# A change to a kernel

A Trainium2 kernel in raw Bass. Each change is traced through the code before it is run; then its result is given, and at the end why.

## The inputs

From the reference program:

~~~python
D_MODEL = 1024
BATCH = 1
SEQ = 256
DEPTH = 2
CHUNK = 64
N_META = 16
N_PAD = CHUNK - N_META
N_MIXERS = 2
RMS_EPS = 1e-6
L2_EPS = 1e-6
GDN_QK_HEADS = 8
GDN_V_HEADS = 16
GDN_HEAD_DIM = 128
GDN_CONV = 4
GDN_KEY_DIM = GDN_QK_HEADS * GDN_HEAD_DIM
GDN_VAL_DIM = GDN_V_HEADS * GDN_HEAD_DIM
GDN_QKV_DIM = 2 * GDN_KEY_DIM + GDN_VAL_DIM
GDN_IN = GDN_QKV_DIM + GDN_VAL_DIM + 2 * GDN_V_HEADS
ML_HEADS = 4
ML_QK_DIM = 128
ML_V_DIM = 256
ML_GATE_CAP = 15.0
ML_QK_TOT = ML_HEADS * ML_QK_DIM
ML_V_TOT = ML_HEADS * ML_V_DIM
ML_IN = 2 * ML_QK_TOT + 2 * ML_V_TOT + 2 * ML_HEADS
FFN_DIM = 2816
FFN_CONV = 3
N_GDN_LAYERS = (DEPTH + 1) // 2
N_ML_LAYERS = DEPTH // 2
MEM_LEN = 256
POOL_GROUPS = 4
POOL_WINDOWS = (2, 4, 8, 16)
POOL_WIDTH = D_MODEL // 2
POOL_GC = POOL_WIDTH // POOL_GROUPS
N_HEADS = 8
HEAD_DIM = 64
ATTN_WIDTH = N_HEADS * HEAD_DIM
IDX_HEADS = 8
IDX_DIM = 64
TOPK_MAX = 256
Q_BLOCK = 128
ATTN_SCALE = HEAD_DIM ** -0.5
MEM_HEADS = 4
MEM_HEAD_DIM = 128
def setup_inputs(seed=0):
    out = dict(first_inputs(seed))
    for name, value in second_inputs(seed + 1).items():
        if name != "x":
            out[name + "_2"] = value
    return out
def setup_inputs(seed=0):
    import zlib
    import numpy as np
    out = dict(_drawn_inputs(seed))
    spreads = {}
    factors = {'ffn_conv_b': 3.852,
     'norm_g_2': 7.088,
     'pool_scale_2': 8.0,
     'mem_norm_g_2': 8.0,
     'rel_bias_2': 2.898}
    for name, (base, spread) in spreads.items():
        noise = np.random.default_rng([zlib.crc32(name.encode()), seed]).standard_normal(out[name].shape)
        drawn = base * np.exp(spread * noise) if base else spread * noise
        out[name] = __import__('jax').numpy.asarray(drawn.astype(out[name].dtype))
    for name, factor in factors.items():
        out[name] = (out[name] * factor).astype(out[name].dtype)
    return out
~~~

## The kernel

This version passes the check below. Parts that the changes do not touch are left out, as marked.

~~~python
from contextlib import ExitStack
import numpy as np
import concourse.bass as bass
from concourse import mybir
F32 = mybir.dt.float32
F32R = mybir.dt.float32r
ALU = mybir.AluOpType
ACT = mybir.ActivationFunctionType
AX = mybir.AxisListType.X
D = 1024
KD = 8
T = 272
TT = [(0, 16), (16, 128), (144, 128)]
NF = 22
NEG = -1e30
MARK = -3e38
UNIT = 1024
SLAB = 2 * UNIT
NSLOT = 3
NSPLIT = 5
NUNIT = 412
AHEAD = 4
EPS = 1e-6
VEC = [("norm_w", 64), ("gconv", 128), ("fconv", 264), ("fb", 88), ("gnw", 1), ("mnw", 8), ("ng2", 16),
       ("mg2", 16), ("psc", 8), ("fg2", 8), ("alog", 16), ("dtb", 16), ("gb", 2), ("eps", 1), ("eps128", 1),
       ("one", 1), ("invc", 64)]
VOFF = {}
NV = 0
# ... lines 29 to 31 left out
LV = [1, 2, 4, 8, 16, 32, 64]
CST = [("ident", 128), ("U", 128), ("NM", T), ("lm", 128 * len(LV)), ("ones", 128), ("adm", 384)]
COFF = {}
NC_ = 0
# ... lines 36 to 38 left out
class Queues:
    def __init__(self, ctx, nc):
        self.names = ["pe", "act", "dve", "pool", "sp"]
        self.sem = {e: ctx.enter_context(nc.semaphore(f"s_{e}")) for e in self.names}
        self.count = {e: 0 for e in self.names}
        self.items = {e: [] for e in self.names}
        self.on_sig = []
    def put(self, e, fn, *waits, sig=True):
        need, todo = [], list(waits)
        while todo:
            w = todo.pop(0)
            if isinstance(w, tuple) and len(w) == 2 and isinstance(w[1], int):
                need.append(w)
            else:
                todo[:0] = w
        if sig:
            self.count[e] += 1
        self.items[e].append((need, fn, self.sem[e] if sig else None))
        return (self.sem[e], self.count[e])
    def now(self):
        return [(self.sem[e], self.count[e]) for e in ("pe", "act", "dve", "pool") if self.count[e]]
    def emit(self, e, eng):
        seen = {}
        for need, fn, sem in self.items[e]:
            for s, v in need:
                if seen.get(id(s), 0) < v:
                    eng.wait_ge(s, v)
                    seen[id(s)] = v
            ins = fn(eng)
            if sem is not None:
                ins.then_inc(sem, 1)
class Banks:
    def __init__(self, aps):
        self.aps, self.free, self.idle = aps, [[] for _ in aps], list(range(len(aps)))
    def get(self):
        i = self.idle.pop(0)
        return i, self.aps[i], self.free[i]
    def put(self, i, *toks):
        self.free[i] = list(toks)
        self.idle.append(i)
def build(nc, arr, dbg=None):
    plan = []
    with ExitStack() as ctx:
        q = Queues(ctx, nc)
        def sb(name, shape, dt=F32):
            return ctx.enter_context(nc.sbuf_tensor(name, shape, dt))
# ... lines 85 to 89 left out
        hsT = sb("hsT", [128, KD, T])
        aH = sb("aH", [128, KD, T], F32R)
        aL = sb("aL", [128, KD, T], F32R)
        mixT = sb("mixT", [128, KD, T])
# ... lines 94 to 98 left out
        ARENA = 22040
# ... lines 100 to 102 left out
        psum = [ctx.enter_context(nc.psum_tensor(f"ps{i}", [128, 512], F32)) for i in range(8)]
        st_banks = Banks(psum[0:1])
        fg = Banks(psum[1:3])
        bg = Banks(psum[3:8])
        s_ld = ctx.enter_context(nc.semaphore("s_ld"))
        s_x = ctx.enter_context(nc.semaphore("s_x"))
        s_out = ctx.enter_context(nc.semaphore("s_out"))
        s_rb = ctx.enter_context(nc.semaphore("s_rb"))
        s_mw = ctx.enter_context(nc.semaphore("s_mw"))
        s_ml = ctx.enter_context(nc.semaphore("s_ml"))
        s_r1 = ctx.enter_context(nc.semaphore("s_r1"))
        s_r2 = ctx.enter_context(nc.semaphore("s_r2"))
        s_mem = ctx.enter_context(nc.semaphore("s_mem"))
        s_slot = [ctx.enter_context(nc.semaphore(f"s_slot{i}")) for i in range(NSLOT)]
        s_dbg = ctx.enter_context(nc.semaphore("s_dbg"))
        ndbg = [0]
        top = [0]
        def reset(at=0):
            top[0] = at
        def al(*shape, r=False, at=None):
            n = 1
            for s in shape:
                n *= s
            o = top[0] if at is None else at
            v = (arenaR if r else arena)[:, o:o + n]
            if at is None:
                top[0] += n
            assert o + n <= ARENA, o + n
            if len(shape) == 2:
                v = v.rearrange("p (a b) -> p a b", a=shape[0])
            elif len(shape) == 3:
                v = v.rearrange("p (a b c) -> p a b c", a=shape[0], b=shape[1])
            return v
        def C(name, a=0, n=None):
            o = COFF[name] + a
            return cst[:, o:o + (n if n is not None else dict(CST)[name] - a)]
        def V(name, i, p=128, n=1):
            o = VOFF[name] + i
            return vec[0:p, o:o + n]
        ident, U, NM, ones = C("ident"), C("U"), C("NM"), C("ones")
        plan_at = {"u": -1, "col": UNIT}
        split_tok = []
        unit_end = {}
        modes = ["ad"]
        def split(u):
            s, n = u // 2, u % NSPLIT
            raw = ring[:, s % NSLOT, (u % 2) * UNIT:(u % 2 + 1) * UNIT]
            arrived = (s_slot[s % NSLOT], 16 * (s // NSLOT + 1))
            free = unit_end[u - NSPLIT] if u >= NSPLIT else []
            md = modes[u % len(modes)]
            eh, el = {"a": "act", "d": "dve"}[md[0]], {"d": "dve", "p": "pool"}[md[1]]
            th = cp(splitH[:, n, :], raw, arrived, free, e=eh)
            tl = tt(splitL[:, n, :], raw, splitH[:, n, :].bitcast(F32), ALU.subtract, th, e=el)
            split_tok.append([th, tl])
        def prefetch(u):
            while len(split_tok) < min(u + 1, NUNIT):
                split(len(split_tok))
        def take(n, key):
            if plan_at["col"] == UNIT:
                plan_at["u"] += 1
                plan_at["col"] = 0
                prefetch(plan_at["u"] + AHEAD - 1)
            u, c = plan_at["u"], plan_at["col"]
            if c >= UNIT // 2:
                prefetch(u + AHEAD)
            assert c + n <= UNIT
            plan_at["col"] += n
            plan.append((u // 2, (u % 2) * UNIT + c, n, key))
            x = u % NSPLIT
            return (splitH[:, x, c:c + n], splitL[:, x, c:c + n], split_tok[u] if c == 0 else [],
                    u if plan_at["col"] == UNIT else None)
        def mm(out, lhsT, rhs, start, stop, *w, sig=False):
            return q.put("pe", lambda e: e.matmul(out, lhsT, rhs, start=start, stop=stop), *w, sig=sig)
        def mm3(out, blk, x, start, stop, *w, sig=False, flip=False, last=True):
            h, l, tok, end = blk
            end = end if last else None
            pairs = [(h, x[0]), (h, x[1]), (l, x[0])]
            for n, (a, b) in enumerate(pairs):
                if flip:
                    a, b = b, a
                t = mm(out, a, b, start and n == 0, stop and n == 2, tok if n == 0 else [], list(w) if n == 0 else [],
                       sig=(sig or end is not None) and n == 2)
            if end is not None:
                unit_end[end] = t
            return t
        def mmf(out, lhs, rhs, start, stop, *w, sig=False):
            mm(out, lhs[0].bitcast(F32), rhs, start, False, *w)
            return mm(out, lhs[1].bitcast(F32), rhs, False, stop, sig=sig)
        def tr(out, in_, *w, sig=False):
            n = in_.shape[0]
            return q.put("pe", lambda e: e.transpose(out, in_, ident[0:n, 0:n]), *w, sig=sig)
        def act(out, in_, f, *w, bias=0.0, scale=1.0, accum=None):
            return q.put("act", lambda e: e.activation(out, in_, f, bias=bias, scale=scale, accum_out=accum), *w)
        def tt(out, a, b, op, *w, e="dve"):
            return q.put(e, lambda g: g.tensor_tensor(out, a, b, op), *w)
        def ts(out, a, s1, op0, *w, s2=None, op1=None):
            if op1 is None:
                return q.put("dve", lambda g: g.tensor_scalar(out, a, s1, None, op0), *w)
            return q.put("dve", lambda g: g.tensor_scalar(out, a, s1, s2, op0, op1), *w)
        def stt(out, a, s, b, op0, op1, *w):
            return q.put("dve", lambda g: g.scalar_tensor_tensor(out=out, in0=a, scalar=s, in1=b, op0=op0, op1=op1), *w)
        def cp(out, a, *w, e="dve"):
            if e == "act":
                return q.put("act", lambda g: g.activation(out, a, ACT.Copy), *w)
            return q.put(e, lambda g: g.tensor_copy(out, a), *w)
        def parts(hi, lo, src, *w, eh="act", el="dve"):
            th = cp(hi, src, *w, e=eh)
            return [th, tt(lo, src, hi.bitcast(F32), ALU.subtract, th, e=el)]
        def rcp(out, a, *w):
            return q.put("dve", lambda g: g.reciprocal(out, a), *w)
        def bc(ap, n):
            p, a = ap.shape
            return ap.unsqueeze(2).broadcast_to([p, a, n])
        def bcm(ap, n):
            p, a = ap.shape
            return ap.unsqueeze(1).broadcast_to([p, n, a])
        def dump(name, ap, *w):
            if dbg is None or name not in dbg:
                return
            shape = list(ap.shape)
            o = nc.dram_tensor("dbg_" + name, shape, F32, kind="ExternalOutput").ap()
            ndbg[0] += 1
            n = ndbg[0]
            q.put("pool", lambda e: e.dma_start(o, ap).then_inc(s_dbg, 16), q.now(), sig=False)
            for e in ("pe", "act", "dve", "pool"):
                q.put(e, lambda g: g.wait_ge(s_dbg, 16 * n), sig=False)
        gens = []
        def step():
            while gens:
                try:
                    next(gens[0])
                    return
                except StopIteration:
                    gens.pop(0)
        def drain():
            while gens:
                step()
        def dense(key, cols, K, rhs, n, w, evac, steps=1):
            at = [(x + 1) * K // steps - 1 for x in range(steps)]
            for m, c0 in enumerate(cols):
                i, b, free = fg.get()
                for k in range(K):
                    t = mm3(b[:, 0:n], take(128, (*key, k * 128, c0, 128)), rhs(k), k == 0, k == K - 1,
                            (w[k] if isinstance(w, dict) else w) if m == 0 else [], free if k == 0 else [], sig=k == K - 1)
                    if k == K - 1:
                        fg.put(i, *evac(m, b, t))
                    for _ in range(at.count(k)):
                        step()
        class Stats:
            def __init__(self, n, buf=None, w=()):
                self.n, self.k, self.late = n, 0, []
                self.buf, self.w = sq if buf is None else buf, list(w)
                self.i, self.b, self.free = st_banks.get()
            def square(self, ap, tok):
                k = self.k
                self.k += 1
                if k % 4 == 3:
                    t = tt(self.buf[:, k, 0:self.n], ap, ap, ALU.mult, tok, self.w, e="pool")
                else:
                    t = act(self.buf[:, k, 0:self.n], ap, ACT.Square, tok, self.w)
                self.late.append((k, t))
            def add(self, keep=0):
                while len(self.late) > keep:
                    k, t = self.late.pop(0)
                    self.t = mm(self.b[:, 0:self.n], ones, self.buf[:, k, 0:self.n], k == 0, k == KD - 1, t, self.free,
                                sig=k == KD - 1)
            def end(self):
                self.add()
                nst[0] += 1
                r = rsts[nst[0] % 2]
                t = act(ssr[:, 0:self.n], self.b[:, 0:self.n], ACT.Sqrt, self.t, rfree, bias=V("eps", 0), scale=1.0 / D)
                st_banks.put(self.i, t)
                t = rcp(r[:, 0:self.n], ssr[:, 0:self.n], t)
                rfree[:] = [t]
                return r[:, 0:self.n], t
        def norm_to(src, n, g, gi, stats, skip=0):
            r, t = stats.end()
            r = r[:, skip:skip + n]
            ta = {}
            for k in range(KD):
                t1 = stt(sq[:, k, 0:n], src[:, k, :], V(g, gi + k), r, ALU.mult, ALU.mult, t)
                ta[k] = parts(aH[:, k, 0:n], aL[:, k, 0:n], sq[:, k, 0:n], t1, el="pool" if k % 2 else "dve")
            return ta
        def both(h, l, n=T):
            return lambda k: (h[:, k, 0:n], l[:, k, 0:n])
        rhsA = both(aH, aL)
        def mix_out(key, K, rhs, w, steps=1):
            st = Stats(T)
            def evac(m, b, t):
                t = cp(mixT[:, m, :], b[:, 0:T], t)
                st.square(mixT[:, m, :], t)
                st.add(1)
                return [t]
            dense(key, [128 * m for m in range(KD)], K, rhs, T, w, evac, steps)
            return st
        def add_norm(g, gi, st):
            r, t = st.end()
            st2 = Stats(T)
            for k in range(KD):
                t1 = stt(mixT[:, k, :], mixT[:, k, :], V(g, gi + k), r, ALU.mult, ALU.mult, t)
                t1 = tt(hsT[:, k, :], hsT[:, k, :], mixT[:, k, :], ALU.add, t1)
                st2.square(hsT[:, k, :], t1)
                st2.add(1)
            return st2
        def narrow(key, c0, n, banks_, w):
            i, b, free = banks_.get()
            for k in range(KD):
                t = mm3(b[:, 0:w], take(128, (*key, "pad", k * 128, c0, n)), (aH[:, k, 0:w], aL[:, k, 0:w]), k == 0, k == KD - 1,
                        ta[k], free, sig=k == KD - 1)
            return i, b, t
        reset()
        xt = al(3, D)
        q.put("sp", lambda e: e.dma_start(xt[0:16, 0, :], arr["meta_tokens"]).then_inc(s_x, 16), sig=False)
        for c in (1, 2):
            src = arr["x"][0, (c - 1) * 128:c * 128, :]
            q.put("sp", lambda e, c=c, src=src: e.dma_start(xt[:, c, :], src).then_inc(s_x, 16), sig=False)
        q.put("sp", lambda e: e.dma_start(cst[:, :], arr["cst"]).then_inc(s_ld, 16), sig=False)
        q.put("sp", lambda e: e.dma_start(vec[:, :], arr["vec"]).then_inc(s_ld, 16), sig=False)
        LD, XL = (s_ld, 32), (s_x, 48)
        st = Stats(T)
        for k in range(KD):
            i, b, free = fg.get()
            for c, (o, P) in enumerate(TT):
                t = tr(b[:, o:o + P], xt[0:P, c, k * 128:(k + 1) * 128], LD, XL, free, sig=c == 2)
            t = cp(hsT[:, k, :], b[:, 0:T], t)
            fg.put(i, t)
            st.square(hsT[:, k, :], t)
            st.add(1)
        ta = norm_to(hsT[:, :, :], T, "norm_w", 0, st)
        reset()
        oT = al(16, T)
# ... lines 334 to 337 left out
        BETA, G_, NG, EG, NEG_EG, EKT, EGL = range(7)
        def GS(c, n, P, h=0, m=16):
            return gs[0:P, c, n * 16 + h:n * 16 + h + m]
# ... lines 341 to 348 left out
        def gates():
            i, b, t = narrow(("gdn_w_in", 0), 6144, 32, bg, T)
            t = cp(gT[0:32, :], b[0:32, 0:T], t)
            bg.put(i, t)
            te = act(nea, V("alog", 0, 128, 16), ACT.Exp)
            yield
            i, b, free = bg.get()
            for c, (o, P) in enumerate(TT):
                t2 = tr(b[0:P, c * 32:(c + 1) * 32], gT[0:32, o:o + P], t, free, sig=c == 2)
            yield
# ... lines 359 to 401 left out
        W = []
# ... lines 403 to 405 left out
        S = fsq[:, 1088:1600].rearrange("p (a b) -> p a b", a=4)
# ... lines 407 to 409 left out
        RB = [dict(zip(("vn", "vs", "oo", "rr"), first))] + \
# ... lines 411 to 417 left out
        def pump():
            while live:
                for _ in range(len(live)):
                    x = live.pop(0)
                    try:
                        idle = next(x)
                    except StopIteration:
                        break
                    live.append(x)
                    if not idle:
                        break
                yield
        def start(x):
            live.append(x)
            if not gens:
                gens.append(pump())
        def banks(n):
            while len(bg.idle) < n:
                yield True
# ... lines 437 to 450 left out
        def core(g, par, tin):
            qk = qkT[g % 3]
            Q, K = qk[:, 0:2, :], qk[:, 2:4, :]
# ... lines 454 to 718 left out
        for ph in range(5):
# ... lines 720 to 732 left out
            late = []
            def evac(m, b, t):
                for f in late:
                    f()
                late.clear()
                kind, x = tiles[m]
                if kind < 3:
                    if kind == 2:
                        while vtdone[0] < ph:
                            step()
                    dst = qkT[ph % 3][:, m, :] if m < 4 else vT[:, m - 4, :]
                    t1 = act(dst, b[:, 0:T], ACT.Copy, t, wait if m < 4 else list(vTfree), scale=V("gconv", 4 * x + 3))
                    for d in range(1, 4):
                        t1 = stt(dst[:, d:T], b[:, 0:T - d], V("gconv", 4 * x + 3 - d), dst[:, d:T], ALU.mult, ALU.add, t1)
                    tap[m] = t1
                    if m % 4 == 3:
                        full = qkT[ph % 3][:, :, :] if m == 3 else vT[:, :, :]
                        late.append(lambda: tq.append(act(full, full, ACT.Silu, [tap[n] for n in range(m - 3, m + 1)])))
                    return [t1]
                gz = x // 4
                if gz == 2:
                    while vtdone[0] < 4:
                        step()
                buf = vT if gz == 2 else szT
                tap[x] = cp(buf[:, x % 4, :], b[:, 0:T], t, list(vTfree) if gz == 2 else list(szfree), e="act" if x % 2 else "dve")
                if x % 4 == 3:
                    def gate():
                        t2 = act(buf[:, :, :], buf[:, :, :], ACT.Silu, [tap[n] for n in range(x - 3, x + 1)])
                        if gz == 3:
                            tz3.append(t2)
                            return
                        while gz not in gdone:
                            step()
                        for h, e in ((0, "dve"), (2, "pool")):
                            o_ = oT[:, 4 * gz + h:4 * gz + h + 2, :]
                            szfree.append(tt(o_, o_, buf[:, h:h + 2, :], ALU.mult, t2, gdone[gz], e=e))
                    late.append(gate)
                return [tap[x]]
            dense(("gdn_w_in", 0), [(4096 if kd == 3 else 0) + 128 * x for kd, x in tiles], KD, rhsA, T, ta, evac, steps=6)
            for f in late:
                f()
            if ph == 0:
                drain()
            if ph < 4:
                start(core(ph, par, tq))
        drain()
        top[0] = 16 * T
        oH, oL = al(16, T, r=True), al(16, T, r=True)
        tend = q.now()
        tos = {}
        for g in range(4):
            x = slice(4 * g, 4 * g + 4)
            t = parts(oH[:, x, :], oL[:, x, :], oT[:, x, :], tend, el="pool" if g == 3 else "dve")
            tos.update({k: t for k in range(4 * g, 4 * g + 4)})
        st = add_norm("norm_w", 8, mix_out(("gdn_w_out", 0), 16, both(oH, oL), tos))
        dump("hs_a", hsT[:, :, :])
        def ffn_area():
            reset()
            return al(NF, T, r=True), al(NF, T, r=True), [al(T) for _ in range(6)]
        def ffn(layer, st, fH, fL, ct):
            fence = q.now()
            ta = norm_to(hsT[:, :, :], T, "norm_w", layer * 32 + 16, st)
            cfr = [fence] * 6
            hold = {}
            tap = {}
            tact = {}
            cols = []
            for j in range(NF):
                cols += [128 * j, 128 * (NF + j)]
            def evac(m, b, t):
                x = cols[m] // 128
                s = m % 6
                wi = layer * 132 + 3 * x
                t1 = act(ct[s], b[:, 0:T], ACT.Identity, t, cfr[s], scale=V("fconv", wi + 2), bias=V("fb", layer * 44 + x))
                for d in (1, 2):
                    t1 = stt(ct[s][:, d:T], b[:, 0:T - d], V("fconv", wi + 2 - d), ct[s][:, d:T], ALU.mult, ALU.add, t1)
                tap[m] = t1
                later(m - 1)
                return [t1]
            def later(m):
                s, j = m % 6, m // 2
                if m < 0:
                    return
                if m % 2 == 0:
                    hold[m] = act(ct[s], ct[s], ACT.Silu, tap[m])
                    if m >= 2:
                        x = (m - 1) % 6
                        cfr[x] = cfr[x - 1] = tact[j - 1] = parts(fH[:, j - 1, :], fL[:, j - 1, :], ct[x], hold[m - 1], fence,
                                                                  el="pool")
                else:
                    hold[m] = tt(ct[s], ct[s - 1], ct[s], ALU.mult, tap[m], hold[m - 1], e="pool")
                    if j == NF - 1:
                        tact[j] = parts(fH[:, j, :], fL[:, j, :], ct[s], hold[m], fence, el="pool")
            dense(("ffn_w_up", layer), cols, KD, rhsA, T, ta, evac)
            later(2 * NF - 1)
            return add_norm("norm_w", layer * 32 + 24, mix_out(("ffn_w_down", layer), NF, both(fH, fL), tact))
        area = ffn_area()
        rrep = al(8, 511)
        relb = al(8)
        hot = al(511)
        scr = nc.dram_tensor("rel_scratch", [8, 128, 511], F32, kind="Internal").ap()
        def rel_bias(fence):
            q.put("pool", lambda e: e.dma_start(relb[0:32, :], arr["rel_bias_2"]).then_inc(s_rb, 16), fence, sig=False)
            q.put("pool", lambda e: e.dma_start(hot[0:32, :], arr["hot"]).then_inc(s_rb, 16), sig=False)
            for _ in range(4):
                yield
            tl = []
            for h in range(8):
                i, b, free = bg.get()
                t = mm(b[:, 0:511], relb[0:32, h:h + 1].broadcast_to([32, 128]), hot[0:32, :], True, True, (s_rb, 32), free,
                       sig=True)
                yield
                t = cp(rrep[:, h, :], b[:, 0:511], t, fence)
                bg.put(i, t)
                tl.append(t)
            q.put("pool", lambda e: e.dma_start(scr.rearrange("h p n -> p h n"), rrep).then_inc(s_r1, 16), tl, sig=False)
        gens.append(rel_bias(q.now()))
        st = ffn(0, st, *area)
        drain()
        dump("hs_b", hsT[:, :, :])
        fence = q.now() + [(s_r1, 16)]
        ta = norm_to(hsT[:, :, :], T, "norm_w", 32, st)
        reset()
        mq = al(4, T)
        mk = al(4, T)
        mv = al(8, T)
        og = al(8, T)
        vt = al(3, 4, 257)
        li = al(T)
        lf = al(T)
        bb = al(T)
        cc = al(T)
        MM = al(T)
        mrow = al(T)
        ctok = al(3, 4)
        mtok = al(3, 4)
        WD = [al(4, T - o) for o, P in TT]
        ed = [al(T), al(T)]
        hh = [al(4, 256) for _ in range(2)]
        hT = mixT
        hH, hL = al(8, T, r=True), al(8, T, r=True)
        f8 = al(3, 6, 4)
        gb15 = al(2)
        tgb = ts(gb15[0:4, :], V("gb", 0, 4, 2), 1.0 / 15, ALU.mult, fence)
        ib, b, t = narrow(("ml_w_in", 0), 3072, 4, fg, T)
        ib2, b2, t2 = narrow(("ml_w_in", 0), 3076, 4, fg, T)
        t1 = act(li[0:4, :], b[0:4, 0:T], ACT.Tanh, t, fence, tgb, scale=1.0 / 15, bias=gb15[0:4, 0:1])
        t2 = act(lf[0:4, :], b2[0:4, 0:T], ACT.Tanh, t2, fence, scale=1.0 / 15, bias=gb15[0:4, 1:2])
        fg.put(ib, t1)
        fg.put(ib2, t2)
        t2 = act(lf[0:4, :], lf[0:4, :], ACT.Exp, t2, scale=-15.0)
        t2 = act(lf[0:4, :], lf[0:4, :], ACT.Ln, t2, bias=V("one", 0, 4))
        t2 = ts(lf[0:4, :], lf[0:4, :], -1.0, ALU.mult, t2)
        tb = q.put("dve", lambda g: g.memset(cc[0:4, :], 0.0), fence)
        tb = q.put("dve", lambda g: g.tensor_tensor_scan(bb[0:4, :], lf[0:4, :], cc[0:4, :], 0.0, ALU.add, ALU.add), t2, tb)
        tc = stt(cc[0:4, :], li[0:4, :], 15.0, bb[0:4, :], ALU.mult, ALU.subtract, tb, t1)
        tM = q.put("dve", lambda g: g.tensor_tensor_scan(MM[0:4, :], cc[0:4, :], cc[0:4, :], 0.0, ALU.max, ALU.max), tc)
        tm_ = tt(mrow[0:4, :], bb[0:4, :], MM[0:4, :], ALU.add, tM)
        tones = q.put("pool", lambda g: g.memset(vt[:, :, :, 256:257], 1.0), fence)
        mtk = {}
        def ml_evac(m, b, t):
            if m < 4:
                t2 = act(mq[:, m, :], b[:, 0:T], ACT.Copy, t, fence, scale=128.0 ** -0.5)
            elif m < 8:
                t2 = cp(mk[:, m - 4, :], b[:, 0:T], t, fence)
            elif m < 16:
                t2 = cp(mv[:, m - 8, :], b[:, 0:T], t, fence, e="act" if m % 2 else "dve")
            else:
                t2 = act(og[:, m - 16, :], b[:, 0:T], ACT.Sigmoid, t, fence)
            mtk[m] = t2
            return [t2]
        thl = {}
        def ml_core():
# ... lines 906 to 950 left out
            def products(ci):
                oi, Pi = TT[ci]
                F = lambda n: f8[0:Pi, ci, n, :]
                ts_ = []
                for h in range(4):
# ... lines 956 to 963 left out
                    bg.put(i, t3)
                    ts_ += [t1, t2]
                    yield
                if ci == 0:
# ... lines 968 to 971 left out
                t = tt(F(4), F(4), F(2), ALU.mult, t)
                t = act(F(4), F(4), ACT.Sqrt, t, bias=V("eps", 0, Pi), scale=1.0 / 256)
                t = rcp(F(5), F(4), t)
                tf[ci] = tt(F(5), F(5), F(2), ALU.mult, t)
# ... lines 976 to 978 left out
            def back(ci):
                oi, Pi = TT[ci]
                tn = []
                for h in range(4):
                    x = hh[ci % 2][0:Pi, h, :]
                    f = f8[0:Pi, ci, 5, h:h + 1]
                    tn.append(act(x, x, ACT.Copy, tf[ci], scale=f) if h % 2 else ts(x, x, f, ALU.mult, tf[ci]))
                yield
                for h in range(4):
                    while 17 + 2 * h not in mtk:
                        yield
                    i, b, free = bg.get()
# ... lines 991 to 993 left out
                    for x in range(2):
                        t3 = stt(hT[:, 2 * h + x, oi:oi + Pi], b[:, x * Pi:(x + 1) * Pi], V("mnw", 2 * h + x),
                                 og[:, 2 * h + x, oi:oi + Pi], ALU.mult, ALU.mult, t, mtk[16 + 2 * h + x], fence)
                    bg.put(i, t3)
                    if ci == 2:
                        t3 = parts(hH[:, 2 * h:2 * h + 2, :], hL[:, 2 * h:2 * h + 2, :], hT[:, 2 * h:2 * h + 2, :], t3, fence)
                        thl[2 * h] = thl[2 * h + 1] = t3
                    yield
            yield from products(0)
            yield from products(1)
            yield from back(0)
            yield from products(2)
            yield from back(1)
            yield from back(2)
        cols = [128 * m for m in range(24)]
        dense(("ml_w_in", 0), cols[:8], KD, rhsA, T, ta, ml_evac)
        gens.append(ml_core())
        dense(("ml_w_in", 0), cols[8:], KD, rhsA, T, ta, lambda m, b, t: ml_evac(8 + m, b, t), steps=3)
        drain()
        st = add_norm("norm_w", 40, mix_out(("ml_w_out", 0), KD, both(hH, hL), thl))
        dump("hs_c", hsT[:, :, :])
        N = 256
        xT = hsT[:, :, 16:T]
        area = ffn_area()
        memx = al(2, D)
        memN = al(KD, N)
        mst = al(8)
        YB = ARENA - 16 * N
        assert top[0] <= YB
        mH0, mL0 = al(KD, N, r=True, at=YB), al(KD, N, r=True, at=YB + KD * N)
        mscr = nc.dram_tensor("mem_scratch", [128, KD, N], F32, kind="Internal").ap()
        tmem = {}
        def memory(fence):
            for x in range(2):
                src = arr["mem_2"][0, x * 128:(x + 1) * 128, :]
                q.put("pool", lambda e, x=x, src=src: e.dma_start(memx[:, x, :], src).then_inc(s_mem, 16), fence, sig=False)
            for _ in range(4):
                yield
            tq = []
            junk = memN.rearrange("p a b -> p (a b)")
            for x in range(2):
                t = act(junk[:, x * D:(x + 1) * D], memx[:, x, :], ACT.Square, (s_mem, 32), fence, accum=mst[:, x:x + 1])
                t = act(mst[:, 2 + x:3 + x], mst[:, x:x + 1], ACT.Sqrt, t, bias=V("eps", 0), scale=1.0 / D)
                t = rcp(mst[:, 4 + x:5 + x], mst[:, 2 + x:3 + x], t)
                tq.append(ts(memx[:, x, :], memx[:, x, :], mst[:, 4 + x:5 + x], ALU.mult, t))
                yield
            tl = []
            for k in range(KD):
                i, b, free = bg.get()
                for x in range(2):
                    t = tr(b[:, x * 128:(x + 1) * 128], memx[:, x, k * 128:(k + 1) * 128], tq, free, sig=x == 1)
                yield
                t = cp(memN[:, k, :], b[:, 0:N], t, fence)
                bg.put(i, t)
                tl.append(t)
            q.put("pool", lambda e: e.dma_start(mscr, memN).then_inc(s_mw, 16), tl, sig=False)
            for k in range(KD):
                t = ts(memN[:, k, :], memN[:, k, :], V("mg2", k), ALU.mult, (s_mw, 16))
                tmem[0, k] = parts(mH0[:, k, :], mL0[:, k, :], memN[:, k, :], t, fence)
                yield
        gens.append(memory(q.now()))
        st = ffn(1, st, *area)
        drain()
        dump("hs_d", hsT[:, :, :])
        bgs, bg2 = Banks(psum[3:6]), Banks(psum[6:8])
        bgs.free, bg2.free = bg.free[0:3], bg.free[3:5]
        assert len(bg.idle) == 5
        bg = bgs
        reset()
        bias0 = al(8, 128)
        bias1 = al(8, 256)
        mark = top[0]
        def skew(base, W_):
            a = scr[0:8, 0:128, 0:W_]
            return bass.AP(a.tensor, base, [[510, 128], [128 * 511, 8], [1, W_]])
        fence = q.now()
        q.put("pool", lambda e: e.dma_start(bias0, skew(255, 128)).then_inc(s_r2, 16), (s_r1, 16), fence, sig=False)
        q.put("pool", lambda e: e.dma_start(bias1, skew(127, 256)).then_inc(s_r2, 16), sig=False)
        tbias = (s_r2, 32)
        rhsN = both(aH, aL, N)
        for l in range(2):
            fence = q.now()
            if l == 0:
                ta = norm_to(xT, N, "ng2", 0, st, 16)
            else:
                ta = norm_to(xT, N, "ng2", 8, st)
            reset(mark)
            ikT = al(N)
            iqT = al(4, N)
            iw = al(2, 8)
            iwT = rl0 = al(N)
            acc = al(N)
            rl = [rl0, al(N)]
            bmx = [al(N), al(N)]
            mx8 = al(8)
            madd = [al(128), al(N)]
            m1 = top[0]
            aqT = al(4, N)
            akT = al(4, N)
            avt = al(2, 512)
            Lg = [al(N), al(N)]
# ... lines 1095 to 1108 left out
            mH1, mL1 = al(KD, N, r=True, at=m2), al(KD, N, r=True, at=m1)
            zz, pool_z = mixT[:, 0:4, 0:N], mixT[:, 4:8, 0:N]
            tk = {}
            def to(name, dst, f=ACT.Copy, w=()):
                def evac(m, b, t):
                    if f == ACT.Copy and m % 2 == 0:
                        tk[name, m] = cp(dst[:, m, :], b[:, 0:N], t, fence, w)
                    else:
                        tk[name, m] = act(dst[:, m, :], b[:, 0:N], f, t, fence, w)
                    return [tk[name, m]]
                return evac
            def four(name, dst, c0, f=ACT.Copy, steps=1, w=()):
                dense(("w_in_2", l), [c0 + 128 * m for m in range(4)], KD, rhsN, N, ta, to(name, dst, f, w), steps=steps)
                return [tk[name, m] for m in range(4)]
            def tokens(name, h, lo, key, c0, dst, w):
                ib = [fg.get() for _ in range(2)]
                for k in range(KD):
                    blk = take(512, (*key, k * 128, c0, 512))
                    for x in range(2):
                        sl = slice(x * 128, (x + 1) * 128)
                        t = mm3(ib[x][1][:, :], blk, (h[:, k, sl], lo[:, k, sl]), k == 0, k == KD - 1, w[k], ib[x][2],
                                sig=k == KD - 1, flip=True, last=x == 1)
                        if k == KD - 1:
                            tk[name, x] = cp(dst[:, x, :], ib[x][1][:, :], t, fence, e="act" if x else "dve")
                    if k % 2:
                        step()
                for x in range(2):
                    fg.put(ib[x][0], tk[name, x])
            tm = {k: tmem[l, k] for k in range(KD)}
            dense(("w_mem_kv_2", l), [128 * m for m in range(4)], KD, both(mH, mL, N), N, tm, to("mk", mkT))
            tokens("mv", mH, mL, ("w_mem_kv_2", l), 512, mvt, tm)
            i, b, free = fg.get()
            for k in range(KD):
                t = mm3(b[:, 0:N], take(128, ("w_in_2", l, "dup", k * 128, 3584, 64)), rhsN(k), k == 0, k == KD - 1, ta[k], free,
                        sig=k == KD - 1)
            tik = cp(ikT, b[:, 0:N], t, fence)
            fg.put(i, tik)
            i, b, t = narrow(("w_in_2", l), 3648, 8, fg, N)
            t = act(iwT[0:8, :], b[0:8, 0:N], ACT.Copy, t, fence, scale=(64.0 ** -0.5) * (8.0 ** -0.5))
            fg.put(i, t)
            tiq = four("iq", iqT, 3072)
            i, b, free = fg.get()
            for x in range(2):
                t2 = tr(b[:, x * 8:x * 8 + 8], iwT[0:8, x * 128:(x + 1) * 128], t, free, sig=x == 1)
            tiw = cp(iw[:, :, :], b[:, 0:16].rearrange("p (a b) -> p a b", a=2), t2, fence)
            fg.put(i, tiw)
            def half(ap, h):
                return ap[64 * (h % 2):64 * (h % 2) + 64]
            def index():
                prev = fence
                rfree = [fence, fence]
                for x, Wd in ((0, 128), (1, 256)):
                    a0 = C("adm", 0, 128) if x == 0 else C("adm", 128, 256)
                    ta_ = cp(acc[:, 0:Wd], a0, prev)
                    for h in range(8):
                        i, b, free = bg.get()
                        t = mm(b[:, 0:Wd], half(iqT, h)[:, h // 2, x * 128:(x + 1) * 128], half(ikT, h)[:, 0:Wd], True, True,
                               tiq, tik, free, sig=True)
                        tr_ = act(rl[h % 2][:, 0:Wd], b[:, 0:Wd], ACT.Relu, t, rfree[h % 2])
                        bg.put(i, tr_)
                        ta_ = stt(acc[:, 0:Wd], rl[h % 2][:, 0:Wd], iw[:, x, h:h + 1], acc[:, 0:Wd], ALU.mult, ALU.add, tr_,
                                  ta_, tiw)
                        rfree[h % 2] = [ta_]
                        yield
                    t = ta_
                    for r in range(8):
                        t = q.put("dve", lambda g, n=Wd: g.max(mx8, acc[:, 0:n]), t)
                        t = q.put("dve", lambda g, n=Wd: g.match_replace(acc[:, 0:n], mx8, acc[:, 0:n], MARK), t)
                        if r % 3 == 2:
                            yield
                    t = ts(madd[x], acc[:, 0:Wd], MARK, ALU.not_equal, t, s2=NEG, op1=ALU.mult)
                    tk["madd", x] = t
                    prev = [t]
            gens.append(index())
            four("aq", aqT, 1024, steps=3)
            four("ak", akT, 1536, steps=3)
            tokens("av", aH, aL, ("w_in_2", l), 2048, avt, ta)
            def softmax_pv(x, h, nb, pi, t, vtok_, vcols, tv_, bo, freeo):
                yield from banks(1)
# ... lines 1188 to 1200 left out
            def turns(*chains):
                chains = list(chains)
                while chains:
                    c = chains.pop(0)
                    try:
                        next(c)
                    except StopIteration:
                        continue
                    chains.append(c)
                    yield
# ... lines 1211 to 1344 left out
                    def evac_g(m_, b, t):
                        tk["g"] = act(gate[s2], b[:, 0:N], ACT.Sigmoid, t, gfree[s2])
                        return [tk["g"]]
                    def evac_b(m_, b, t):
                        if br == 0:
                            t2 = tt(sq[:, m, 0:N], b[:, 0:N], gate[s2], ALU.mult, t, tk["g"])
                            tmg[m] = t2
                        else:
                            t2 = tt(pbuf[s2], b[:, 0:N], gate[s2], ALU.mult, t, tk["g"], pfree[s2])
                            tmg[m] = tt(sq[:, m, 0:N], sq[:, m, 0:N], pbuf[s2], ALU.add, t2, tmg[m], e="pool")
                            pfree[s2] = [tmg[m]]
                            if br == 2:
                                tmg[m] = parts(gH[:, m, :], gL[:, m, :], sq[:, m, 0:N], tmg[m], tbr)
                        gfree[s2] = [t2]
                        return [t2]
# ... lines 1360 to 1365 left out
            if l == 0:
                q.put("pool", lambda e: e.dma_start(sq[:, :, 0:N], mscr).then_inc(s_ml, 16), list(tmg.values()), sig=False)
                def regain(tall=tall, mH1=mH1, mL1=mL1):
                    for _ in range(4):
                        yield
                    for k in range(KD):
                        t = ts(sq[:, k, 0:N], sq[:, k, 0:N], V("mg2", 8 + k), ALU.mult, (s_ml, 16), tall)
                        tmem[1, k] = parts(mH1[:, k, :], mL1[:, k, :], sq[:, k, 0:N], t, tall)
                        if k % 2:
                            yield
                gens.append(regain())
            def evac_x(m, b, t):
                t2 = tt(xT[:, m, :], b[:, 0:N], xT[:, m, :], ALU.add, t)
                st.square(xT[:, m, :], t2)
                st.add(1)
                return [t2]
# ... lines 1382 to 1389 left out
        for x in range(2):
# ... lines 1391 to 1397 left out
            dst = arr["out"][0, x * 128:(x + 1) * 128, :]
            q.put("act", lambda e, x=x, dst=dst: e.dma_start(dst, fin[:, x, :]).then_inc(s_out, 16), q.now(), sig=False)
        q.put("act", lambda e: e.wait_ge(s_out, 32), sig=False)
        if ndbg[0]:
            q.put("pool", lambda e: e.wait_ge(s_dbg, 16 * ndbg[0]), sig=False)
        assert plan_at["u"] + 1 == NUNIT and plan_at["col"] == UNIT, (plan_at["u"] + 1, plan_at["col"])
        nslab = (NUNIT + 1) // 2
        wst = nc.dram_tensor("wst", [nslab, 128, SLAB], F32, kind="ExternalInput").ap()
        block = ctx.enter_context(nc.Block())
        @block.gpsimd
        def _(eng):
            q.emit("pool", eng)
        @block.scalar
        def _(eng):
            q.emit("act", eng)
        @block.vector
        def _(eng):
            q.emit("dve", eng)
        @block.tensor
        def _(eng):
            q.emit("pe", eng)
        @block.sync
        def _(eng):
            q.emit("sp", eng)
            seen = {}
            for s in range(nslab):
                if s >= NSLOT:
                    for u in (2 * (s - NSLOT), 2 * (s - NSLOT) + 1):
                        sem, v = split_tok[u][1]
                        if seen.get(id(sem), 0) < v:
                            eng.wait_ge(sem, v)
                            seen[id(sem)] = v
                eng.dma_start(ring[:, s % NSLOT, :], wst[s]).then_inc(s_slot[s % NSLOT], 16)
# ... lines 1431 to 1435 left out
    def put(name, a, off=0):
        c[:a.shape[0], COFF[name] + off:COFF[name] + off + a.shape[1]] = a
# ... lines 1438 to 1448 left out
def buckets():
    rel = np.arange(511) - 255
    n = np.abs(rel)
    large = 8 + (np.log(np.maximum(n, 1) / 8.0) / np.log(128.0) * 8).astype(np.int64)
    large = np.minimum(large, 15)
    bucket = np.where(rel > 0, 16, 0) + np.where(n < 8, n, large)
    return ((np.arange(32)[:, None] == bucket[None, :]) * 1.0).astype(np.float32)
def vectors(a):
    v = np.zeros((128, NV), np.float32)
    def put(name, x):
        v[:x.shape[0], VOFF[name]:VOFF[name] + x.shape[1]] = x
    def feat(x):
        return np.asarray(x).reshape(-1, 128).T
# ... lines 1462 to 1484 left out
    for s, c, cols, key in plan:
# ... lines 1486 to 1495 left out
def kernel(**inputs):
    import concourse.bacc as _bacc
    from concourse.bass_utils import run_bass_kernel_spmd as _run
    return launch(inputs, None, _bacc, _run)
def launch(inputs, dbg, _bacc, _run):
    a = {k: np.asarray(v) for k, v in inputs.items()}
    nc = _bacc.Bacc("TRN2", target_bir_lowering=False, num_devices=1)
    arrays = {"cst": constants(), "vec": vectors(a), "hot": buckets()}
    for n in ("x", "meta_tokens", "mem_2", "rel_bias_2"):
        arrays[n] = np.ascontiguousarray(a[n])
    arr = {n: nc.dram_tensor(n, list(v.shape), F32, kind="ExternalInput").ap() for n, v in arrays.items()}
    arr["out"] = nc.dram_tensor("out", [1, 256, D], F32, kind="ExternalOutput").ap()
    plan, n = build(nc, arr, dbg)
    arrays["wst"] = pack(a, plan, n)
    r = _run(nc, [arrays], core_ids=[0])
    return r.results[0]["out"]
~~~

## The check

Each version is built for the chip and then run in the instruction-level simulator with its race detector on. The run must end, and the outputs must be finite and agree with the reference within bounds. A version can fail by a data race, a semaphore race, a deadlock, NaN or inf, wrong values, a read of memory that it has not written, or a refusal by the build. The simulator fills memory that was never written with NaN and refuses most reads of bytes that still belong to an earlier tile.

## Change 1, to the kernel above

~~~diff
--- before.py
+++ after.py
@@ -241,6 +241,18 @@
             at = [(x + 1) * K // steps - 1 for x in range(steps)]
             for m, c0 in enumerate(cols):
                 i, b, free = fg.get()
+                if m == 0 and K == KD and isinstance(w, dict) and plan_at["col"] == UNIT:
+                    blks = [take(128, (*key, k * 128, c0, 128)) for k in range(K)]
+                    for k, (h, lo, tok, end) in enumerate(blks):
+                        mm(b[:, 0:n], h, rhs(k)[0], k == 0, False, tok, w[k][0], free if k == 0 else [])
+                        mm(b[:, 0:n], lo, rhs(k)[0], False, False)
+                    for k, (h, lo, tok, end) in enumerate(blks):
+                        t = mm(b[:, 0:n], h, rhs(k)[1], False, k == K - 1, w[k], sig=k == K - 1)
+                    unit_end[end] = t
+                    fg.put(i, *evac(m, b, t))
+                    for _ in range(steps):
+                        step()
+                    continue
                 for k in range(K):
                     t = mm3(b[:, 0:n], take(128, (*key, k * 128, c0, 128)), rhs(k), k == 0, k == K - 1,
                             (w[k] if isinstance(w, dict) else w) if m == 0 else [], free if k == 0 else [], sig=k == K - 1)
@@ -253,14 +265,20 @@
                 self.n, self.k, self.late = n, 0, []
                 self.buf, self.w = sq if buf is None else buf, list(w)
                 self.i, self.b, self.free = st_banks.get()
-            def square(self, ap, tok):
+            def square(self, ap, tok, psum=False):
                 k = self.k
                 self.k += 1
-                if k % 4 == 3:
+                if k % 4 == 3 and not psum:
                     t = tt(self.buf[:, k, 0:self.n], ap, ap, ALU.mult, tok, self.w, e="pool")
                 else:
                     t = act(self.buf[:, k, 0:self.n], ap, ACT.Square, tok, self.w)
                 self.late.append((k, t))
+                return t
+            def pair(self, ap, tok):
+                k = self.k
+                self.k += 2
+                t = act(self.buf[:, k:k + 2, 0:self.n], ap, ACT.Square, tok, self.w)
+                self.late += [(k, t), (k + 1, t)]
             def add(self, keep=0):
                 while len(self.late) > keep:
                     k, t = self.late.pop(0)
@@ -275,9 +293,8 @@
                 t = rcp(r[:, 0:self.n], ssr[:, 0:self.n], t)
                 rfree[:] = [t]
                 return r[:, 0:self.n], t
-        def norm_to(src, n, g, gi, stats, skip=0):
+        def norm_to(src, n, g, gi, stats):
             r, t = stats.end()
-            r = r[:, skip:skip + n]
             ta = {}
             for k in range(KD):
                 t1 = stt(sq[:, k, 0:n], src[:, k, :], V(g, gi + k), r, ALU.mult, ALU.mult, t)
@@ -286,24 +303,54 @@
         def both(h, l, n=T):
             return lambda k: (h[:, k, 0:n], l[:, k, 0:n])
         rhsA = both(aH, aL)
-        def mix_out(key, K, rhs, w, steps=1):
+        def mix_out(key, K, rhs, w, g, gi, steps=1):
             st = Stats(T)
             def evac(m, b, t):
-                t = cp(mixT[:, m, :], b[:, 0:T], t)
-                st.square(mixT[:, m, :], t)
+                t1 = ts(mixT[:, m, :], b[:, 0:T], V(g, gi + m), ALU.mult, t)
+                t2 = st.square(b[:, 0:T], t, psum=True)
                 st.add(1)
-                return [t]
+                return [t1, t2]
             dense(key, [128 * m for m in range(KD)], K, rhs, T, w, evac, steps)
             return st
-        def add_norm(g, gi, st):
+        def add_norm(st, g, gi, adds=True):
             r, t = st.end()
             st2 = Stats(T)
-            for k in range(KD):
-                t1 = stt(mixT[:, k, :], mixT[:, k, :], V(g, gi + k), r, ALU.mult, ALU.mult, t)
-                t1 = tt(hsT[:, k, :], hsT[:, k, :], mixT[:, k, :], ALU.add, t1)
-                st2.square(hsT[:, k, :], t1)
-                st2.add(1)
+            st2.scaled = {}
+            r2 = bcm(r, 2)
+            pair = lambda x, j: x[:, 2 * j:2 * j + 2, :]
+            t1 = {}
+            for j in (0, 3, 1, 2):
+                t1[j] = tt(pair(mixT, j), pair(mixT, j), r2, ALU.mult, t, e="pool" if j == 3 else "dve")
+                if j == 3:
+                    t1[j] = tt(pair(hsT, j), pair(hsT, j), pair(mixT, j), ALU.add, t1[j], e="pool")
+                elif j:
+                    t1[j - 1] = tt(pair(hsT, j - 1), pair(hsT, j - 1), pair(mixT, j - 1), ALU.add, t1[j - 1])
+            t1[2] = tt(pair(hsT, 2), pair(hsT, 2), pair(mixT, 2), ALU.add, t1[2])
+            for j in range(4):
+                st2.pair(pair(hsT, j), t1[j])
+                for k in (2 * j, 2 * j + 1):
+                    st2.scaled[k] = act(mixT[:, k, :], hsT[:, k, :], ACT.Copy, t1[j], scale=V(g, gi + k))
+                if adds:
+                    st2.add(2)
             return st2
+        def norm_scaled(n, st, skip=0):
+            r, t = st.end()
+            r2 = bcm(r[:, skip:skip + n], 2)
+            ta, t1 = {}, {}
+            src = lambda j: mixT[:, 2 * j:2 * j + 2, skip:skip + n]
+            dst = lambda x, j: x[:, 2 * j:2 * j + 2, 0:n]
+            def lo(j, e):
+                t2 = tt(dst(aL, j), src(j), dst(aH, j).bitcast(F32), ALU.subtract, th[j], e=e)
+                for k in (2 * j, 2 * j + 1):
+                    ta[k] = [th[j], t2]
+            th = {}
+            for j in range(4):
+                t1[j] = tt(src(j), src(j), r2, ALU.mult, t, st.scaled[2 * j], st.scaled[2 * j + 1])
+                th[j] = cp(dst(aH, j), src(j), t1[j], e="act")
+                if j >= 1:
+                    lo(j - 1, "pool" if j == 2 else "dve")
+            lo(3, "pool")
+            return ta
         def narrow(key, c0, n, banks_, w):
             i, b, free = banks_.get()
             for k in range(KD):
@@ -784,14 +831,14 @@
             x = slice(4 * g, 4 * g + 4)
             t = parts(oH[:, x, :], oL[:, x, :], oT[:, x, :], tend, el="pool" if g == 3 else "dve")
             tos.update({k: t for k in range(4 * g, 4 * g + 4)})
-        st = add_norm("norm_w", 8, mix_out(("gdn_w_out", 0), 16, both(oH, oL), tos))
+        st = add_norm(mix_out(("gdn_w_out", 0), 16, both(oH, oL), tos, "norm_w", 8), "norm_w", 16)
         dump("hs_a", hsT[:, :, :])
         def ffn_area():
             reset()
             return al(NF, T, r=True), al(NF, T, r=True), [al(T) for _ in range(6)]
-        def ffn(layer, st, fH, fL, ct):
+        def ffn(layer, st, fH, fL, ct, *then):
             fence = q.now()
-            ta = norm_to(hsT[:, :, :], T, "norm_w", layer * 32 + 16, st)
+            ta = norm_scaled(T, st)
             cfr = [fence] * 6
             hold = {}
             tap = {}
@@ -825,7 +872,7 @@
                         tact[j] = parts(fH[:, j, :], fL[:, j, :], ct[s], hold[m], fence, el="pool")
             dense(("ffn_w_up", layer), cols, KD, rhsA, T, ta, evac)
             later(2 * NF - 1)
-            return add_norm("norm_w", layer * 32 + 24, mix_out(("ffn_w_down", layer), NF, both(fH, fL), tact))
+            return add_norm(mix_out(("ffn_w_down", layer), NF, both(fH, fL), tact, "norm_w", layer * 32 + 24), *then)
         area = ffn_area()
         rrep = al(8, 511)
         relb = al(8)
@@ -847,11 +894,11 @@
                 tl.append(t)
             q.put("pool", lambda e: e.dma_start(scr.rearrange("h p n -> p h n"), rrep).then_inc(s_r1, 16), tl, sig=False)
         gens.append(rel_bias(q.now()))
-        st = ffn(0, st, *area)
+        st = ffn(0, st, *area, "norm_w", 32)
         drain()
         dump("hs_b", hsT[:, :, :])
         fence = q.now() + [(s_r1, 16)]
-        ta = norm_to(hsT[:, :, :], T, "norm_w", 32, st)
+        ta = norm_scaled(T, st)
         reset()
         mq = al(4, T)
         mk = al(4, T)
@@ -1010,7 +1057,7 @@
         gens.append(ml_core())
         dense(("ml_w_in", 0), cols[8:], KD, rhsA, T, ta, lambda m, b, t: ml_evac(8 + m, b, t), steps=3)
         drain()
-        st = add_norm("norm_w", 40, mix_out(("ml_w_out", 0), KD, both(hH, hL), thl))
+        st = add_norm(mix_out(("ml_w_out", 0), KD, both(hH, hL), thl, "norm_w", 40), "norm_w", 48)
         dump("hs_c", hsT[:, :, :])
         N = 256
         xT = hsT[:, :, 16:T]
@@ -1052,7 +1099,7 @@
                 tmem[0, k] = parts(mH0[:, k, :], mL0[:, k, :], memN[:, k, :], t, fence)
                 yield
         gens.append(memory(q.now()))
-        st = ffn(1, st, *area)
+        st = ffn(1, st, *area, "ng2", 0, False)
         drain()
         dump("hs_d", hsT[:, :, :])
         bgs, bg2 = Banks(psum[3:6]), Banks(psum[6:8])
@@ -1073,10 +1120,6 @@
         rhsN = both(aH, aL, N)
         for l in range(2):
             fence = q.now()
-            if l == 0:
-                ta = norm_to(xT, N, "ng2", 0, st, 16)
-            else:
-                ta = norm_to(xT, N, "ng2", 8, st)
             reset(mark)
             ikT = al(N)
             iqT = al(4, N)
@@ -1136,6 +1179,7 @@
                     fg.put(ib[x][0], tk[name, x])
             tm = {k: tmem[l, k] for k in range(KD)}
             dense(("w_mem_kv_2", l), [128 * m for m in range(4)], KD, both(mH, mL, N), N, tm, to("mk", mkT))
+            ta = norm_scaled(N, st, 16) if l == 0 else norm_to(xT, N, "ng2", 8, st)
             tokens("mv", mH, mL, ("w_mem_kv_2", l), 512, mvt, tm)
             i, b, free = fg.get()
             for k in range(KD):
~~~

### Trace

1. The diff, hunk by hunk.
- `dense`: a new first-column path for `K == KD`, dict `w`, unit boundary; touches `fg` banks, `splitH/L`, `unit_end`, `w[k][0]`.
- `Stats.square` gains `psum` and a return value; `Stats.pair` squares two chunks into `sq`.
- `norm_to` loses `skip`.
- `mix_out`: `evac` reads bank `b` by `ts` (DVE) and by `st.square(..., psum=True)` (ACT); writes `mixT`, `sq`.
- `add_norm`: works in pairs on `mixT`, `hsT`, DVE and Pool; writes `st2.scaled` into `mixT`.
- `norm_scaled`: new; `mixT`, `aH`, `aL`.
- Call sites: new `norm_w` offsets 8/16, 24/32, 40/48, 56/`ng2` 0.
- Loop over `l`: the norm moves below the `w_mem_kv_2` `dense`.
No buffer and no semaphore is added.

2. `evac` in `mix_out`. `dense` produces `t` from the last `mm3` of column `m` (`sig=k == K - 1`), a token `(s_pe, v)`. Before the change the bank had one reader, `cp(mixT[:, m, :], b[:, 0:T], t)`, and the square read SBUF after that copy. Now:
`t1 = ts(mixT[:, m, :], b[:, 0:T], V(g, gi + m), ALU.mult, t)` goes on "dve".
`t2 = st.square(b[:, 0:T], t, psum=True)` goes on "act" for every k, since `not psum` is false: `act(self.buf[:, k, 0:self.n], ap, ACT.Square, tok, self.w)`.
`tok` is `t`, the PE token, not `t1`. `self.w` is `list(())`, empty, for `Stats(T)`.

3. Does anything order `t1` against `t2`? First use: `gdn_w_out`, K = 16, m = 0..7, banks taken in turn from `fg = Banks(psum[1:3])`.
- m = 0: DVE waits `s_pe >= v0`, ACT waits `s_pe >= v0`. `emit` adds only the waits in `need`. `st.add(1)` has one entry in `late` and issues nothing. The prefetch splits put ACT copies and DVE subtracts on the same queues; each subtract waits its own ACT copy `th`, which stands earlier on ACT than `t2` or later on DVE than `t1`, so no wait separates the pair.
- m = 3: formerly Pool read `mixT`; now ACT reads the bank, same waits.
- m = 7: `st.add(1)` issues the stats matmul k = 6, waiting `t2` of m = 6; it orders PE after ACT and nothing more.
Both engines are released by one increment and read 128 partitions × 272 fp32 columns of one bank, all four quadrants.

4. Is read against read harmful? The Trainium skill, "PSUM — Partial Sum Buffer", states that any two different engines on one bank × quadrant at once raise `PSUM_COLLISION`, a ScalarE read with a VectorE read included, and that colliding readers mostly get wrong data. Raw Bass adds no dependency here. The existing FFN `evac` also uses both engines on one bank, but chains them: `stt(..., t1)` waits for the ACT instruction. The new code has no such chain. Finding: an unordered ACT/DVE pair on one PSUM bank, eight times in each of four `mix_out` calls. Bank reuse is covered: `return [t1, t2]` feeds `fg.put`, and the next k = 0 matmul waits `free`.

5. The new `dense` path, met earlier in program order. Eight `take(128)` from `col == UNIT` fill 8 × 128 = 1024 = `UNIT`, so the last block has `end = u` and `unit_end[end] = t` is set. At c = 512 `prefetch(u + 4)` splits into slot `(u+4) % 5`, needing `unit_end[u - 1]`, set already by the previous unit. Only block 0 carries `split_tok[u]`; all eight lie in that unit and the wait precedes them on PE. The three products h·H, lo·H, h·L are all present; `start` only on the first matmul, `stop` on the last. The number of `take` calls is unchanged, so the `NUNIT` assert is untouched. `steps` calls of `step()` equal `len(at)`.

6. Is `w[k][0]` always a token? `ta[k]`, `tmem[l, k]` and `thl[k]` are lists `[th, tl]` from `parts` or `lo`; index 0 is the producer of the hi part, which the first loop reads. The second loop waits `w[k]` whole before reading the lo part. `tos` (K = 16) and `tact` (K = 22) never enter. If `ml_w_out` enters, `evac` is as in step 2.

7. `add_norm` by hand. j = 0: DVE mult pair 0. j = 3: Pool mult, Pool add waiting `t1[3]`. j = 1: DVE mult pair 1, add pair 0 waiting `t1[0]`. j = 2: mult pair 2, add pair 1. Then add pair 2. Each pair is added once. Are the `mixT` writes by `ts` complete? For DVE, `ts` of m = 7 precedes `rcp` on the queue, and every mult waits the `rcp` token `t`; the Pool mult of pair 3 reads chunks 6 and 7 after that token. No explicit wait on `t1` of m = 7 exists, as none existed on the old `cp`; the ordering rests on the strict FIFO queue with the later DVE token. The broadcast `r2` has shape [128, 2, 272], matching a pair. Pool touches only SBUF.

8. `st2.pair` overwrites `sq`, read by the stats matmuls of `st`. ACT waited for the last of them at the Sqrt in `end`, and `t1[j]` descends from that Sqrt; matmuls complete in program order per the Trainium skill, "TensorE: Matmul & The Clock Gate". `scaled[k]` overwrites `mixT` chunk k after `t1[j]`, the add that last read it. `st2.add(2)` issues 0, 2, 2, 2 matmuls and `end` the last two; with `adds=False` all eight come at `end`.

9. Gains. Old: post-norm 8, pre-norm 16; 24, 32; 40, 48; 56, then `ng2` 0. The new arguments give the same pairs: `mix_out` 8 with `add_norm` 16, `layer*32+24` with `*then`, 40 with 48. Multiplying by the gain before `r` keeps the order of the old `stt`, which took `V(g, gi + k)` first and `r` second. The square is still of the unscaled bank.

10. `norm_scaled`. `th[j]` waits `t1[j]`; `lo(0)` DVE, `lo(1)` Pool, `lo(2)` DVE, `lo(3)` Pool, each waiting `th[j]`. All eight `ta[k]` are set. Earlier PE readers of `aH/aL` precede the stats matmuls that `t` descends from. With skip 16, columns 16..271 match `xT`.

11. Later writers of `mixT`. In `back`, `hT = mixT` is written with `fence`, taken before `norm_scaled`; the write also waits `mtk[16 + ...]`, whose matmuls follow PE waits on every `ta[k]`, which closes it. `zz` and `pool_z` are written in lines left out.

12. The moved norm. `ta` is first used by the "dup" matmuls, below the assignment; the `w_mem_kv_2` `dense` uses `tm`. `fence` no longer precedes anything it missed, since it was taken before the norm already. For l = 1, what `regain` and the left-out lines do with `sq` around `norm_to` cannot be fully traced, and it lies after the finding.

13. Weighing. Steps 5, 6, 8, 9 and 10 close on printed waits; step 7 holds by queue order; step 12 is partly open but late. Step 4 is structural: nothing orders the two PSUM readers on any schedule, first at m = 0 of `gdn_w_out`. The version is expected to fail there with a PSUM bank conflict, reported as a data race.

Verdict before the run: it fails with a data race (chance of passing: 12 in 100).

### Result

The version failed with a data race.

~~~text
PsumBankConflict: PSUM bank conflict (core 0): Activation READ(ps1) and the earlier DVE READ(ps1) both use PSUM bank 1, partitions 0-31, and nothing orders them: the earlier instruction is DVE instruction #646 and engine Activation is only synchronized with DVE instructions through #643.
Prior Instruction I-4515 : DVE TensorScalarPtr wait:S[s_pe]>=362 out=[dt.float32@mixT_set:[[2176, 128], [1, 272]]] in=[dt.float32@ps1_set:[[512, 128], [1, 272]], dt.float32@vec_sb_set+8:[[702, 128], [1, 1]]] op0=AluOpType.mult reverse0=False op1=AluOpType.bypass reverse1=False apply_transpose=False is_tensor_scalar_addr=False is_scalar_tensor_tensor=False is_tensor_tensor_scan=False negate_second_output=False  update:S[s_dve]++1
Current Instruction I-1391 : ACT Activation wait:S[s_pe]>=362 out=[dt.float32@sq_set:[[2176, 128], [1, 272]]] in=[dt.float32@ps1_set:[[512, 128], [1, 272]], 0, 1, 0] func=ActivationFunctionType.Square  update:S[s_act]++1
~~~

## Trying a fix

Steps 3 and 4 found this: in `evac` of `mix_out`, DVE #646 (`ts`) and the Activation Square both wait only `s_pe` >= 362 and read ps1, bank 1, with Activation synchronized through DVE #643. The square has to wait for `t1`, as the FFN `evac` chains its readers.

~~~diff
--- before.py
+++ after.py
@@ -308,5 +308,5 @@
             def evac(m, b, t):
                 t1 = ts(mixT[:, m, :], b[:, 0:T], V(g, gi + m), ALU.mult, t)
-                t2 = st.square(b[:, 0:T], t, psum=True)
+                t2 = st.square(b[:, 0:T], t1, psum=True)
                 st.add(1)
                 return [t1, t2]
~~~

The token `t1` orders the Square after the DVE read, and through it after the matmul, in all four `mix_out` calls; `[t1, t2]` still guards bank reuse. The changed wait points to an instruction queued earlier, so it adds no cycle, and no count or space changes. The remaining risk is a hidden second fault: the statistics finished late, after the `w_mem_kv_2` columns, may read a buffer from left-out lines that is already reused. The other printed hazards close, so passing is likely. Chance of passing: 81 in 100.

The patched version passed the check.

The run confirms that waiting on `t1` cures the fault: the Square now follows the DVE read in every `mix_out` column. It gives up only the forbidden overlap of the two reads and keeps the change; no other printed place shows the same slip. "Has to" is too strong, since any order between the readers would serve. The worry over a reused statistics buffer guessed at left-out lines, and the check raised nothing there. The patched version was not run on a chip.

## Why change 1 failed

The rule comes from the Trainium skill, "PSUM — Partial Sum Buffer": two different engines may not touch one bank × quadrant at once, read against read included. Before the change the bank had one reader, `cp(mixT[:, m, :], b[:, 0:T], t)`, and the square read `mixT` in SBUF after it.

A chip would be harmed too where the two reads overlap: that page states that they raise `PSUM_COLLISION` (status 1004) and mostly return wrong data.

The trace in hindsight. Steps 2 to 4 decided it. The count in step 4, "each of four `mix_out` calls", stands: `gdn_w_out`, `ml_w_out` and `ffn_w_down` for layers 0 and 1 make 1 + 1 + 2 = 4.

One clause of step 7 is false: "as none existed on the old `cp`". The old `st.square(mixT[:, m, :], t)` waited on the token of that `cp`, and the stats matmul, the Sqrt and `rcp` descended from the square, so the change removed an explicit wait. The patched version restores that chain through `t1`, so the Pool multiplication of pair 3 no longer rests on DVE queue order alone.

Steps 11 and 12 left open lines that are not printed (`zz`, `pool_z`, `sq` at `l` = 1); the patched version keeps that code, and the check passed.

To carry over. When a change in raw Bass lets two engines read or write the same 32-partition quadrant of one PSUM bank, check that waits, direct or through other instructions, order one access after the other; a shared wait on the matmul orders neither reader against the other.
